# A change to a kernel

A Trainium2 kernel in raw Bass. Each change is traced through the code before it is run; then its result is given, and at the end why.

## The inputs

From the reference program:

~~~python
D_MODEL = 1024
BATCH = 1
SEQ = 512
DEPTH = 1
CHUNK = 64
N_META = 16
Q_BLOCK = 128
HEAD_DIM = 64
H_SB = 8
H_DIFF = 4
D_SB = H_SB * HEAD_DIM
D_DIFF = H_DIFF * 2 * HEAD_DIM
D_MIX = D_SB + D_DIFF
D_IN = 3 * D_SB + 3 * D_DIFF
N_BUCKETS = 32
MAX_DISTANCE = 128
N_EXPERTS = 32
TOP_K = 4
D_FF = D_MODEL
SWIGLU_ALPHA = 1.702
SWIGLU_LIMIT = 7.0
EXPERT_BLOCK = 128
NORM_EPS = 1e-6
SUBLN_EPS = 1e-5
NEG_BIG = -1e30
kernel_name = "hymba_stickbreak_diffattn_gptoss_moe"
_drawn_inputs = setup_inputs
def setup_inputs(seed: int = 0) -> dict:
    key = jax.random.key(seed)
    ks = jax.random.split(key, 20)
    f32 = jnp.float32
    nrm = lambda k, shape, s: jax.random.normal(k, shape, f32) * s
    return {
        "x": nrm(ks[0], (BATCH, SEQ, D_MODEL), 1.0),
        "meta_tokens": nrm(ks[1], (N_META, D_MODEL), 1.0),
        "rel_bias": nrm(ks[2], (N_BUCKETS, H_DIFF), 0.3),
        "attn_norm": 1.0 + nrm(ks[3], (DEPTH, D_MODEL), 0.02),
        "w_in": nrm(ks[4], (DEPTH, D_MODEL, D_IN), D_MODEL ** -0.5),
        "w_out": nrm(ks[5], (DEPTH, D_MIX, D_MODEL), D_MIX ** -0.5),
        "lambda_q1": nrm(ks[6], (DEPTH, HEAD_DIM), 0.1),
        "lambda_k1": nrm(ks[7], (DEPTH, HEAD_DIM), 0.1),
        "lambda_q2": nrm(ks[8], (DEPTH, HEAD_DIM), 0.1),
        "lambda_k2": nrm(ks[9], (DEPTH, HEAD_DIM), 0.1),
        "subln_gain": 1.0 + nrm(ks[10], (DEPTH, 2 * HEAD_DIM), 0.02),
        "ffn_norm": 1.0 + nrm(ks[11], (DEPTH, D_MODEL), 0.02),
        "w_router": nrm(ks[12], (DEPTH, D_MODEL, N_EXPERTS), D_MODEL ** -0.5),
        "b_router": nrm(ks[13], (DEPTH, N_EXPERTS), 0.01),
        "w1": nrm(ks[14], (DEPTH, N_EXPERTS, D_MODEL, 2 * D_FF), D_MODEL ** -0.5),
        "b1": nrm(ks[15], (DEPTH, N_EXPERTS, 2 * D_FF), 0.01),
        "w2": nrm(ks[16], (DEPTH, N_EXPERTS, D_FF, D_MODEL), D_FF ** -0.5),
        "b2": nrm(ks[17], (DEPTH, N_EXPERTS, D_MODEL), 0.01),
        "final_norm": 1.0 + nrm(ks[18], (D_MODEL,), 0.02),
    }
def setup_inputs(seed=0):
    import zlib
    import numpy as np
    out = dict(_drawn_inputs(seed))
    spreads = {}
    factors = {'lambda_k2': 4.229, 'b1': 8.0, 'b2': 8.0, 'final_norm': 2.905}
    for name, (base, spread) in spreads.items():
        noise = np.random.default_rng([zlib.crc32(name.encode()), seed]).standard_normal(out[name].shape)
        drawn = base * np.exp(spread * noise) if base else spread * noise
        out[name] = __import__('jax').numpy.asarray(drawn.astype(out[name].dtype))
    for name, factor in factors.items():
        out[name] = (out[name] * factor).astype(out[name].dtype)
    return out
~~~

## The kernel

This version passes the check below. Parts that the changes do not touch are left out, as marked.

~~~python
import numpy as np
import concourse.bass as bass
from concourse import mybir
from contextlib import ExitStack
F32 = mybir.dt.float32
BF16 = mybir.dt.bfloat16
I32 = mybir.dt.int32
U32 = mybir.dt.uint32
ACT = mybir.ActivationFunctionType
ALU = mybir.AluOpType
AX = mybir.AxisListType
P = 128
D = 1024
KT = D // P
T = 512
TT = T // P
META = 16
NKEY = META + T
HD = 64
HS, HF = 8, 4
NE, TOPK = 32, 4
SLOTS = 32
Q = P // SLOTS
QD = D // Q
# ... lines 25 to 28 left out
CH = 8192
# ... lines 30 to 33 left out
ROUNDS = HS
REL0 = NKEY - 1
NREL = 656
NEG, FAR = -1e30, 3e38
# ... lines 38 to 54 left out
def shape_constants():
# ... lines 56 to 69 left out
    spare = Q * T + np.arange(P)
    a[:, C_D] = np.arange(P) // SLOTS - spare
    a[:, C_B] = spare
    a[:, C_R] = T + np.arange(P) % SLOTS
# ... lines 74 to 87 left out
        self.eng, self.sem, self.n = eng, sem, 0
# ... lines 89 to 92 left out
def build(nc, I, out):
    ctx = ExitStack()
    with ctx:
        def sb(name, shape, dt=F32):
            return ctx.enter_context(nc.sbuf_tensor("sb_" + name, shape, dt))
# ... lines 98 to 105 stand in the diff
        def slot(i):
            return arena[:, i * CH:(i + 1) * CH].rearrange("p (h k n) -> p h k n", h=2, k=KT)
        def w1t(par):
            return arena[:, 3 * par * CH:(3 * par + 2) * CH].rearrange("p (k n) -> p k n", k=KT)
        def w2t(par):
            return arena[:, (3 * par + 2) * CH:(3 * par + 3) * CH].rearrange("p (k n) -> p k n", k=KT)
        stick = arena[:, 0:CH]
# ... lines 113 to 117 left out
        assert o + 14 * P <= CH
        dif = arena[:, CH:2 * CH]
        scb = [dif[:, 2 * i * NKEY:2 * (i + 1) * NKEY].rearrange("p (s n) -> p s n", s=2) for i in range(4)]
        ofs = 8 * NKEY
        aTb = [dif[:, ofs + i * 5 * P:ofs + (i + 1) * 5 * P].rearrange("p (b q) -> p b q", b=5)
               for i in range(2)]
        ofs += 10 * P
        oflat = dif[:, ofs:ofs + HF * TT * P]
        oall = oflat.rearrange("p (u d) -> p u d", d=P)
        ofs += HF * TT * P
        nmd, rsd, rid = (dif[:, ofs + i * 16:ofs + (i + 1) * 16].rearrange("p (b s) -> p b s", b=4)
                         for i in range(3))
# ... lines 130 to 135 stand in the diff
        fsq = arena[:, 5 * D:9 * D].rearrange("p (t d) -> p t d", t=TT)
        fg = arena[:, 9 * D:13 * D].rearrange("p (t d) -> p t d", t=TT)
        wo = slot(2)
        o = 3 * CH
        qs = arena[:, o:o + 4 * T].rearrange("p (f q) -> p f q", f=4)
        o += 4 * T
        qd = arena[:, o:o + 4 * T].rearrange("p (f q) -> p f q", f=4)
# ... lines 143 to 154 stand in the diff
        v = vreg.rearrange("p (t d) -> p t d", t=5)
        o += 5 * D
        bias = arena[:, o:o + HF * NKEY].rearrange("p (h c) -> p h c", h=HF)
        bchunk = arena[0:NE, o:o + D]
        mid = arena[0:NE, o + D:o + D + D // 2].bitcast(BF16)
        o += HF * NKEY
        left = arena[:, o:6 * CH]
        gain = vreg[:, 0:D]
        stage = [vreg[:, D:2 * D], vreg[:, 2 * D:3 * D]]
        stT = [vreg[:, (3 + i) * D:(4 + i) * D].rearrange("p (k n) -> p k n", k=KT) for i in range(2)]
        mx = vreg[0:META, 3 * D:4 * D]
        wr = left[:, 0:KT * NE].rearrange("p (k e) -> p k e", k=KT)
# ... lines 167 to 177 left out
        def turned(o):
            return work[:, o:o + QD].rearrange("p (j n) -> p j n", j=2)
        def pairs(rows, j):
            return rows.rearrange("p (n j) -> p j n", j=2)[:, j, :]
        xg = [work[:, 0:QD], work[:, QD:2 * QD]]
        xT = turned(2 * QD)
        gat = [work[:, 3 * QD:4 * QD], work[:, 4 * QD:5 * QD]]
        actT = turned(5 * QD)
        yb = [work[b * SLOTS:(b + 1) * SLOTS, 6 * QD:10 * QD] for b in range(2)]
# ... lines 187 to 218 left out
        ball = sb("ball", [P, 3 * D], BF16)
# ... lines 220 to 224 left out
        selb = sb("selb", [P, 2, SLOTS], BF16)
# ... lines 226 to 233 left out
        gidx = sb("gidx", [P, 2], I32)
# ... lines 235 to 237 left out
        ss, rs, rinv, ntop = sm[:, 0:5], sm[:, 5:13], sm[:, 13:18], sm[:, 18:19]
        gcol, nlam, lsum, tot = sm[:, 22:23], sm[:, 23:24], sm[:, 24:26], sm[:, 26:27]
        nm, nx, ny, eps6, eps5 = sm[:, 29:33], sm[:, 33:34], sm[:, 34:35], sm[:, 35:36], sm[:, 38:39]
        ones1 = sm[:, 39:40]
        nx5, ny5 = sm[:, 40:45], sm[:, 45:50]
        PS = ctx.enter_context(nc.psum_tensor("PS", [P, 8, 512], F32))
        PF = PS[:, :, :].rearrange("p b n -> p (b n)")
# ... lines 245 to 251 stand in the diff
        rinv_ready, eps_ready = sem("rinv_ready"), sem("eps_ready")
        tr_done, nT_ready = sem("tr_done"), sem("nT_ready")
# ... lines 254 to 265 stand in the diff
        op_done, h_ready, hsq_done, xf_ready = sem("op_done"), sem("h_ready"), sem("hsq_done"), sem("xf_ready")
        xf_out = [sem(f"xf_out{t}") for t in range(TT)]
        h_out, xfT_done, xfT_ready = sem("h_out"), sem("xfT_done"), sem("xfT_ready")
        lg_done, e4_in, e4_ready, msk_ready = sem("lg_done"), sem("e4_in"), sem("e4_ready"), sem("msk_ready")
        rank_done, nb_ready, bs_done, cmp_ready = sem("rank_done"), sem("nb_ready"), sem("bs_done"), sem("cmp_ready")
# ... lines 271 to 275 left out
        w1_full = [[sem(f"w1_full{par}{c}") for c in range(4)] for par in range(2)]
# ... lines 277 to 279 left out
        xg_in = [sem("xg_in0"), sem("xg_in1")]
# ... lines 281 to 284 left out
        actT_done, actT_ready, y_ready, y_out = sem("actT_done"), sem("actT_ready"), sem("y_ready"), sem("y_out")
        acc_in, fin_sq, fin_ready, out_out = sem("acc_in"), sem("fin_sq"), sem("fin_ready"), sem("out_out")
        fin_gain, fin_root, fin_odd = sem("fin_gain"), sem("fin_root"), sem("fin_odd")
        units = [(g, i) for g in range(3) for i in range(5 if g == 2 else 4)]
        units += [(g, i) for i in range(4) for g in (3, 4, 5)] + [(5, 4)]
        is_q = [g in (0, 3) for g, _ in units]
        EARLY = 8
        banks = [(2 * (u % 4), 2 * (u % 4) + 1) if g == 1 else (2 * (u % 4),)
                 for u, (g, _) in enumerate(units[:EARLY])]
        banks += [(3,), (4,), (5,), (3,), (4,)]
        banks += [(5,), (3, 4), (5,), (3,), (4, 5), (3,)] * 2 + [(4,)]
        PSTEPS = KT * (len(units) - EARLY)
        def evicted(u):
            return sum(is_q[:u + 1]) if is_q[u] else u + 1 - sum(is_q[:u + 1])
        def before_in_banks(u):
            return max((x for x in range(u) if set(banks[x]) & set(banks[u])), default=None)
# ... lines 301 to 306 stand in the diff
            return I["w1"][e, c * QD:(c + 1) * QD, :].rearrange("(p j) n -> p j n", j=2)
        def w2v(e, c):
            return I["w2"][e, 2 * c * QD:2 * (c + 1) * QD, :].rearrange("(c p j) n -> p c j n", c=2, j=2)
        def w2d(par, c):
            return w2t(par)[:, 4 * c:4 * c + 4, :].rearrange("p (c j) n -> p c j n", j=2)
        @block.sync
        def _(sp):
            sp.dma_start(mx, I["meta_tokens"]).then_inc(meta_in, 16)
            sp.dma_start(gain, I["attn_norm"].to_broadcast([P, D])).then_inc(gain_in, 16)
            for t in range(TT):
                sp.dma_start(h[:, t, :], I["x"][t * P:(t + 1) * P, :]).then_inc(x_in[t], 16)
            sp.dma_start(gcol, I["subln_gain"].rearrange("a p -> p a")).then_inc(lam_in, 16)
            for j, n in enumerate(("lambda_q1", "lambda_k1", "lambda_q2", "lambda_k2")):
                sp.dma_start(lamv[:, j, :], I[n].to_broadcast([P, HD])).then_inc(lam_in, 16)
            for g in range(6):
                sp.dma_start(slot(g // 2)[:, g % 2], I["w_in"][:, g * 512:(g + 1) * 512]
                             .rearrange("(k p) n -> p k n", p=P)).then_inc(w_in_full[g], 16)
            sp.wait_ge(brow_ready, 2)
            sp.dma_start(btab.ap(), brow.unsqueeze(1).to_broadcast([HF, P, NREL])).then_inc(btab_out, 16)
            sp.wait_ge(btab_out, 16)
# ... lines 327 to 368 stand in the diff
                for par in range(2):
                    e = sp.value_load(order[0:1, bass.ds(2 * i + par, 1)], min_val=0, max_val=NE - 1)
                    last = sp.value_load(btabi[0:1, bass.ds(2 * i + (par - 2), 1)], min_val=1, max_val=MAXBLK)
                    for c in range(4):
                        sp.wait_ge(w1_read, 4 * last + c)
                        sp.dma_start(w1t(par)[:, 2 * c:2 * c + 2, :],
                                     I["w1"][bass.ds(e, 1), c * QD:(c + 1) * QD, :]
                                     .rearrange("e (p j) n -> p (e j) n", j=2)).then_inc(w1_full[par][c], 16)
                    for c in range(2):
                        sp.wait_ge(w2_read if c == 0 else y_done, last)
                        sp.dma_start(w2d(par, c),
                                     I["w2"][bass.ds(e, 1), 2 * c * QD:2 * (c + 1) * QD, :]
# ... lines 381 to 383 left out
            sp.dma_start(fgain, I["final_norm"].to_broadcast([P, D])).then_inc(acc_in, 16)
            sp.wait_ge(y_out, nb * 16)
            for t in range(TT):
                sp.dma_start(fh[:, t, :], acc[t * P:(t + 1) * P, :]).then_inc(x_in[t], 16)
# ... lines 388 to 392 left out
        def _(pool):
            step = Steps(pool, pool_step)
            pool.dma_start(cstage, I["cb"]).then_inc(cb_in, 16)
            zero = Steps(pool, zeros_ready)
            zero(nc.gpsimd.memset(arena[:, 3 * CH + 8 * T:3 * CH + 8 * T + 2 * ZW], 0.0))
# ... lines 398 to 404 left out
            for c in range(3):
                src = I["b1"][:, c * D:(c + 1) * D] if c < 2 else I["b2"]
                pool.dma_start(bchunk, src).then_inc(bch_in, 16)
                pool.wait_ge(bch_in, 16 * (c + 1))
                cols = slice(c * D, (c + 1) * D)
# ... lines 410 to 418 left out
            nc.gpsimd.memset(bias[0:HD, :, NKEY - HD:NKEY], -NEG).then_inc(masked, 1)
            pool.wait_ge(masked, 1)
            pool.wait_ge(proj_done, EARLY)
            zero(nc.gpsimd.memset(wTm, 0.0))
# ... lines 423 to 455 stand in the diff
            with pool.Fori(0, MAXBLK // 2) as i:
                for b in range(2):
                    g = 2 * i + (1 + b)
                    with pool.If(g < nb):
# ... lines 460 to 462 left out
                        pool.wait_ge(y_out, g * 16)
# ... lines 464 to 466 left out
            pool.wait_ge(xg_in[0], (nb + 5) // 2 * 16)
            pool.wait_ge(xg_in[1], (nb + 4) // 2 * 16)
            pool.wait_ge(y_out, nb * 16)
        @block.scalar
        def _(act):
            step = Steps(act, act_step)
            def rsqrt(src, y, n, eps):
                rows = slice(0, src.shape[0])
                step(nc.scalar.activation(y, src, ACT.Ln, scale=1.0 / n, bias=eps[rows]))
                act.activation(y, y, ACT.Exp, scale=-0.5).then_inc(rinv_ready, 1)
            act.preload_act_table_set("natural_log_exp_and_others")
            act.dma_start(ca[:, :], I["ca"]).then_inc(ca_in, 16)
            act.dma_start(ct, I["ct"]).then_inc(ca_in, 16)
            act.dma_start(hot, I["hot"]).then_inc(hot_in, 16)
            act.dma_start(rs[0:NE, 0:HF], I["rel_bias"]).then_inc(hot_in, 16)
            srcs = [mx] + [h[:, t, :] for t in range(TT)]
            def nT_copy(i):
                act.wait_ge(tr_done, i + 1)
                s = 2 * (i % 4)
                rows = META if i == 0 else P
                c0 = 0 if i == 0 else META + (i - 1) * P
                act.activation(nT[:, :, c0:c0 + rows].rearrange("p (b k) n -> p b k n", b=2),
                               PS[:, s:s + 2, :].rearrange("p b (k n) -> p b k n", k=4)[:, :, :, 0:rows],
                               ACT.Copy).then_inc(nT_ready, 1)
            act.wait_ge(eps_ready, 3)
            for i in range(5):
                rows = META if i == 0 else P
                act.wait_ge(meta_in if i == 0 else x_in[i - 1], 16)
                if i == 4:
                    act.wait_ge(ss_done, 1)
                act.activation(PS[0:rows, 2 * (i % 4):2 * (i % 4) + 2, :],
                               srcs[i].rearrange("p (b n) -> p b n", b=2), ACT.Square,
                               accum_out=ss[0:rows, i:i + 1]).then_inc(ss_done, 1)
# ... lines 500 to 503 left out
            def query_copies(u0, u1):
                for u in range(u0, u1):
# ... lines 506 to 508 left out
                    act.wait_ge(proj_done, u + 1)
                    if g == 0:
                        act.activation(qs[:, f, :], PS[:, banks[u][0], :], ACT.Copy).then_inc(q_ready, 1)
# ... lines 512 to 522 left out
            def stick_stay(r):
                act.wait_ge(z_done, 2 * r + 2)
                if r >= 1:
                    act.wait_ge(scan_done, r)
# ... lines 527 to 537 left out
            for r in range(ROUNDS):
# ... lines 539 to 544 left out
                act.activation(wTx[:, 0:4, :], turned(5 * r), ACT.Copy).then_inc(wa_ready, 1)
# ... lines 546 to 550 left out
                act.activation(wTx[:, 4:6, :], turned(5 * r + 1)[:, 0:2, :], ACT.Copy).then_inc(wa_ready, 1)
                upto = EARLY + place_of(r, 3) // KT
# ... lines 553 to 557 left out
                act.activation(wTm[0:META, :, :], turned(5 * r + 3)[0:META, :, :], ACT.Copy).then_inc(wa_ready, 1)
                act.wait_ge(pv_done, r + 1)
                low, high = sorted(HALVES[r % 2])
                act.activation(qs[:, r // 2, :].rearrange("p (t q) -> p t q", q=P)[:, low:high + 1:high - low, :],
                               turned(5 * r + 4)[:, 0:2, :], ACT.Copy).then_inc(stick_ready, 1)
            query_copies(done, len(units))
            def diff_exp(i):
                w = META + P * (i % TT + 1)
                act.wait_ge(sc_ready, 2 * i + 2)
                for s in range(2):
                    sc = scb[i % 4][:, s, 0:w]
                    act.activation(sc, sc, ACT.Exp, scale=-1.0, bias=nmd[:, i % 4, s:s + 1],
                                   accum_out=rsd[:, i % 4, s:s + 1]).then_inc(p_ready, 1)
            def diff_copies(i):
                t = i % TT
                act.wait_ge(aT_done, i + 1)
                act.activation(aTb[i % 2][:, 0:t + 1, :],
                               PS[:, 4, 0:(t + 1) * P].rearrange("p (b q) -> p b q", q=P),
                               ACT.Copy).then_inc(aTx_ready, 1)
            def diff_squares(i):
                act.wait_ge(o_kept, i + 1)
                if i >= 1:
# ... lines 580 to 585 stand in the diff
                diff_copies(i)
                if i + 3 < HF * TT:
                    diff_exp(i + 3)
                diff_squares(i)
            act.wait_ge(osq_done, HF * TT)
            rsqrt(ssd, rinvd, 2 * HD, eps5)
            def token_norm(t):
                act.wait_ge(h_ready, 2 * (t + 1))
# ... lines 594 to 600 stand in the diff
            for t in range(TT):
                if t == 0:
                    token_norm(0)
                act.wait_ge(xfT_done, t + 1)
                if t >= 2:
                    act.wait_ge(lg_done, t - 1)
                act.activation(stT[t % 2].rearrange("p (b k) n -> p b k n", b=2),
                               PS[:, 4:6, :].rearrange("p b (k n) -> p b k n", k=4),
                               ACT.Copy).then_inc(xfT_ready, 1)
# ... lines 610 to 612 left out
                act.activation(e4, v8[:, 0:TOPK], ACT.Exp, bias=ntop[:, 0:1], accum_out=tot)\
                    .then_inc(e4_ready, 1)
            def xT_copy(n, b):
                act.wait_ge(xT_done, n + 1)
                act.activation(xT, PS[:, 7, 0:QD].rearrange("p (j n) -> p j n", j=2), ACT.Copy)\
                    .then_inc(xT_ready, 1)
            def sigmoid(n, b):
                act.wait_ge(gat_ready, n + 1)
                act.activation(PS[:, 2 + b, 0:QD], gat[b], ACT.Sigmoid, scale=HID_ALPHA).then_inc(sig_ready, 1)
# ... lines 622 to 626 left out
            with act.Fori(0, (MAXBLK + 1) // 2) as i:
                for b in range(2):
                    g = 2 * i + b
                    with act.If(g < nb):
                        act.preload_act_table(ACT.Sigmoid)
                        act.wait_ge(actT_done, g + 1)
                        act.activation(actT, PS[:, 6, 0:QD].rearrange("p (j n) -> p j n", j=2), ACT.Copy)\
# ... lines 634 to 640 left out
            for u in (0, 2):
                for t in (u, u + 1):
                    act.wait_ge(x_in[t], 48)
                    act.activation(fsq[:, t, :], fh[:, t, :], ACT.Square, accum_out=ss[:, t:t + 1]).then_inc(fin_sq, 1)
# ... lines 645 to 651 left out
        def _(dve):
# ... lines 653 to 655 left out
            nc.vector.memset(ss, 1.0).then_inc(eps_ready, 1)
            nc.vector.memset(tot, 1.0).then_inc(w1_read, 3)
            def rsqrt(src, y, n, eps, ready, count):
                rows = slice(0, src.shape[0])
# ... lines 660 to 678 left out
            for i in range(5):
                rows = META if i == 0 else P
# ... lines 681 to 684 left out
                nc.vector.scalar_tensor_tensor(stage[i % 2][0:rows, :], srcs[i], rinv[0:rows, i:i + 1],
                                               gain[0:rows, :], ALU.mult, ALU.mult).then_inc(xn_done, 1)
# ... lines 687 to 690 left out
            dve.wait_ge(lam_in, 80)
# ... lines 692 to 694 left out
            nc.vector.tensor_scalar(gcol, gcol, 1.0 - LAMBDA_INIT, None, ALU.mult).then_inc(lam_exp, 1)
            def kept_copies(u0, u1):
                for u in range(u0, u1):
# ... lines 698 to 700 left out
                    dve.wait_ge(proj_done, u + 1)
# ... lines 702 to 708 left out
                    if f == 4:
# ... lines 710 to 713 left out
                        nc.vector.tensor_copy(v[0:META, 4, c0 + 3 * P:c0 + 4 * P],
                                              PS[96:96 + META, b, 0:P]).then_inc(kv_ready, 1)
# ... lines 716 to 724 left out
            def stick_weights(r):
# ... lines 726 to 728 left out
                nc.vector.tensor_tensor_scan(pref[:, 0:ZW][:, ::-1], ub[:, ::-1], zmask[r % 2][:, ::-1], 1.0,
                                             ALU.mult, ALU.max).then_inc(scan_done, 1)
                dve.wait_ge(scan_done, r + 1)
# ... lines 732 to 736 left out
            for r in range(ROUNDS):
                upto = EARLY + place_of(r, 0) // KT
                kept_copies(done, upto)
                done = upto
                if r + 1 < ROUNDS:
                    stick_weights(r + 1)
                upto = EARLY + place_of(r, 2) // KT
# ... lines 744 to 748 left out
            kept_copies(done, len(units))
            def scores(i):
                hh, t, c = i // TT, i % TT, i % 4
                w = META + P * (t + 1)
                lo = w - P * TT if w > 512 else 0
                dve.wait_ge(sc_done, 2 * i + 2)
                if i == 0:
                    dve.wait_ge(masked, 1)
                if i >= 4:
                    dve.wait_ge(aT_done, i - 3)
# ... lines 759 to 767 stand in the diff
                for s in range(2):
                    nc.vector.tensor_tensor_reduce(
                        scb[c][:, s, lo:w], PS[:, n + s, 0:w - lo], bt[:, lo:w], 1.0,
                        nmd[:, c, 2 + s:3 + s] if lo else FAR,
                        ALU.add, ALU.min, nmd[:, c, s:s + 1]).then_inc(sc_ready, 1)
            def difference(i):
                w = META + P * (i % TT + 1)
# ... lines 775 to 777 left out
                p0, p1 = scb[c][:, 0, 0:w], scb[c][:, 1, 0:w]
                step(nc.vector.tensor_scalar(rid[:, c, 2:3], rid[:, c, 1:2], rsd[:, c, 0:1], nlam,
                                             ALU.mult, ALU.mult))
                nc.vector.scalar_tensor_tensor(p0, p1, rid[:, c, 2:3], p0, ALU.mult, ALU.add)\
                    .then_inc(a_ready, 1)
            def meta_copy(i):
                dve.wait_ge(aT_done, i + 1)
                if i == 0:
                    dve.wait_ge(zeros_ready, 12)
                nc.vector.tensor_copy(aTb[i % 2][0:META, 4, :], PS[0:META, 6 + i % 2, 0:P])\
                    .then_inc(aTm_ready, 1)
            def keep(i):
# ... lines 790 to 795 stand in the diff
            scores(2)
            for i in range(HF * TT):
                if i + 1 < HF * TT:
                    difference(i + 1)
                meta_copy(i)
# ... lines 801 to 806 stand in the diff
                o4 = oall[:, hh * TT:(hh + 1) * TT, :]
# ... lines 808 to 827 stand in the diff
                if t + 1 < TT:
                    token_rows(t + 1)
                dve.wait_ge(lg_done, t + 1)
                if t == 0:
                    dve.wait_ge(rout_in, 32)
                step(nc.vector.tensor_tensor(lg, PS[:, 6, 0:NE], br, ALU.add))
# ... lines 834 to 839 left out
                step(nc.vector.tensor_reduce(gr, oh.rearrange("p k e -> p e k"), AX.X, ALU.add))
# ... lines 841 to 845 left out
                step(nc.vector.tensor_reduce(gd, ohg.rearrange("p k e -> p e k"), AX.X, ALU.add))
# ... lines 847 to 856 left out
            for t in range(TT):
                step(nc.vector.scalar_tensor_tensor(rk[:, t, :], PS[:, 6, 64 + t * NE:64 + (t + 1) * NE], 1.0,
                                                    msk[:, t, :], ALU.add, ALU.mult))
# ... lines 860 to 874 left out
            step(nc.vector.scalar_tensor_tensor(junk, PS[0:NE, 7, 0:NE], code, onesf, ALU.is_lt, ALU.mult,
                                                accum_out=rank))
            step(nc.vector.scalar_tensor_tensor(junk, ie0, rank, ct[0:NE, T_PL:T_PL + NE], ALU.is_equal, ALU.mult,
                                                accum_out=place))
# ... lines 879 to 900 left out
            def selector(n, b):
                nc.vector.tensor_scalar(selb[:, b, :], ca[:, C_EXP:C_EXP + 1].to_broadcast([P, SLOTS]),
                                        egf[:, bass.ds(n, 1)], None, ALU.is_equal).then_inc(sel_ready, 1)
# ... lines 904 to 915 left out
            def slot_rows(n, b, r):
                if not (isinstance(r, int) and r == 0):
                    dve.wait_ge(xg_in[b], r * 16)
# ... lines 919 to 923 left out
                nc.vector.tensor_scalar(c6[:, 7:8], c6[:, 5:6], ca[:, C_D:C_D + 1], ca[:, C_B:C_B + 1],
                                        ALU.mult, ALU.add).then_inc(list_step, 1)
                nc.vector.tensor_scalar(c6[:, 8:9], c6[:, 5:6], ca[:, C_R:C_R + 1], ca[:, C_R:C_R + 1],
                                        ALU.mult, ALU.subtract).then_inc(list_step, 1)
                nc.vector.tensor_scalar(gates[:, bass.ds(n, 1)], c6[:, 0:1], c6[:, 1:2], c6[:, 2:3],
                                        ALU.add, ALU.add).then_inc(list_step, 1)
# ... lines 930 to 934 left out
            def hidden(n, b):
# ... lines 936 to 940 left out
                nc.vector.tensor_tensor(gat[b], gat[b], PS[:, 2 + b, 0:QD], ALU.mult).then_inc(hid_step, 1)
                dve.wait_ge(hid_step, 2 * n + 2)
                nc.vector.scalar_tensor_tensor(gat[b], lin, 1.0, gat[b], ALU.add, ALU.mult).then_inc(act_ready, 1)
            def outputs(n, b):
                dve.wait_ge(y_done, n + 1)
                dve.wait_ge(added, n + 1)
                for c in range(Q):
                    rows = slice(c * SLOTS, (c + 1) * SLOTS)
                    nc.vector.tensor_scalar(yb[b][:, c * QD:(c + 1) * QD], PS[rows, 4, 0:QD],
                                            gates[rows, bass.ds(n, 1)], None, ALU.mult).then_inc(y_ready, 1)
                nc.vector.tensor_copy(sidc[:, b:b + 1], sidx[:, bass.ds(n, 1)]).then_inc(y_ready, 1)
# ... lines 952 to 978 left out
            for u in (0, 2):
                for t in (u, u + 1):
                    dve.wait_ge(x_in[t], 48)
                    nc.vector.tensor_tensor(fg[:, t, :], fh[:, t, :], fgain, ALU.mult).then_inc(fin_gain, 1)
            for u in (0, 2):
# ... lines 984 to 986 left out
                nc.vector.tensor_scalar(nx5[:, 4:5], rinv[:, u:u + 1], 1.0, None, ALU.mult).then_inc(fin_root, 1)
# ... lines 988 to 990 left out
        def _(pe):
            mm = nc.tensor.matmul
            pe.wait_ge(consts_ready, 2)
            for i in range(5):
                rows = META if i == 0 else P
# ... lines 996 to 1002 left out
            pe.wait_ge(hot_in, 32)
# ... lines 1004 to 1008 left out
            def project(k0, k1):
                for i in range(k0, k1):
# ... lines 1011 to 1036 left out
                    if k == KT - 1:
                        last.then_inc(proj_done, 1)
            def stick_scores(r):
# ... lines 1040 to 1043 left out
                def part(s, high, sem=None):
                    rows = slice(s * HD, (s + 1) * HD)
# ... lines 1046 to 1053 left out
                part(0, True).then_inc(zlo_done, 1)
                part(1, False)
                part(0, False).then_inc(z_done, 1)
                pe.wait_ge(zlo_done, r + 1)
                part(1, True).then_inc(z_done, 1)
# ... lines 1059 to 1073 left out
            def turn_second(r):
                if r >= 1:
                    pe.wait_ge(stick_ready, r)
# ... lines 1077 to 1090 left out
            def stick_values(r):
                pe.wait_ge(wd_ready, r + 1)
                pe.wait_ge(wa_ready, 3 * r + 3)
                if r == 0:
                    pe.wait_ge(kv_ready, evicted(units.index((2, 4))))
                f, tiles = r // 2, HALVES[r % 2]
                ring = 6 + (5 * r + 4) % 2
                for i, t in enumerate(tiles):
                    col = P * sorted(tiles).index(t)
                    for b in range(t + 2):
                        for s in range(2):
                            hh = 2 * f + s
# ... lines 1103 to 1110 left out
            pos = KT * EARLY + FIRST_SCORES
# ... lines 1112 to 1114 left out
            for r in range(ROUNDS):
                for j in range(6):
                    to = KT * EARLY + place_of(r, j)
                    project(pos, to)
                    pos = to
                    if j == 0 and r + 1 < ROUNDS:
# ... lines 1121 to 1131 left out
            project(pos, KT * len(units))
            pe.wait_ge(kv_ready, sum(not q for q in is_q))
            pe.wait_ge(q_ready, sum(is_q))
            def diff_scores(i):
                hh, t, b0 = i // TT, i % TT, 2 * (i % 2)
                w = META + P * (t + 1)
                lo = w - P * TT if w > 512 else 0
                if i < 2:
                    pe.wait_ge(sg_ready, 2 * ROUNDS)
                else:
                    pe.wait_ge(sc_ready, 2 * i - 2)
# ... lines 1143 to 1153 stand in the diff
                last.then_inc(sc_done, 1)
            def diff_values(i):
                t = i % TT
                pe.wait_ge(a_ready, i + 1)
                if i < 2:
                    pe.wait_ge(stick_ready, ROUNDS)
                else:
                    pe.wait_ge(o_kept, i - 1)
                a = scb[i % 4][:, 0, :]
                for b in range(t + 1):
                    nc.tensor.transpose(PS[:, 4, b * P:(b + 1) * P],
                                        a[:, META + b * P:META + (b + 1) * P], ident)
                nc.tensor.transpose(PS[0:META, 6 + i % 2, 0:P], a[:, 0:META], ident)\
                    .then_inc(aT_done, 1)
            def diff_product(i):
                hh, t = i // TT, i % TT
                pe.wait_ge(aTx_ready, i + 1)
                pe.wait_ge(aTm_ready, i + 1)
                for j, b in enumerate([*range(t + 1), 4]):
# ... lines 1173 to 1178 stand in the diff
            for i in range(HF * TT):
# ... lines 1180 to 1208 stand in the diff
                    pe.wait_ge(xfT_ready, t)
                for k in range(KT):
                    last = nc.tensor.transpose(PS[:, 4 + k // 4, (k % 4) * P:(k % 4) * P + P],
                                               stage[t % 2][:, k * P:(k + 1) * P], ident)
                last.then_inc(xfT_done, 1)
            def logits(t):
                pe.wait_ge(xfT_ready, t + 1)
                if t == 0:
                    pe.wait_ge(rout_in, 32)
                else:
                    pe.wait_ge(e4_in, t)
                for k in range(KT):
                    last = mm(PS[:, 6, 0:NE], stT[t % 2][:, k, :], wr[:, k, :], start=k == 0, stop=k == KT - 1)
# ... lines 1222 to 1230 left out
            for t in range(TT):
                dst = PS[:, 6, 64 + t * NE:64 + (t + 1) * NE]
                for t2 in range(t):
                    mm(dst, onesb, msk[:, t2, :], start=t2 == 0, stop=False)
                last = mm(dst, strib, msk[:, t, :], start=t == 0, stop=True)
            last.then_inc(rank_done, 1)
            for t in range(TT):
                last = mm(PS[0:NE, 7, 0:1], msk[:, t, :], onesb[:, 0:1], start=t == 0, stop=t == TT - 1)
            last.then_inc(rank_done, 1)
            pe.wait_ge(code_ready, 1)
            mm(PS[0:NE, 7, 0:NE], onesf, keyd, start=True, stop=True).then_inc(codes_done, 1)
            pe.wait_ge(place_ready, 1)
            mm(PS[0:NE, 7, 0:NE], onesf, keyd, start=True, stop=True).then_inc(places_done, 1)
            pe.wait_ge(nb_ready, 1)
            mm(PS[0:NE, 7, 0:2], later, nb2, start=True, stop=True).then_inc(bs_done, 1)
# ... lines 1246 to 1250 left out
            mm(PS[0:1, 4, NE:2 * NE], ee[:, 0:1], at, start=True, stop=True).then_inc(tab_done, 1)
            def turn_x(n, b, r):
                pe.wait_ge(xg_in[b], r * 16 + 16)
# ... lines 1254 to 1269 left out
            def up(g, at_place, par, b):
                w = w1t(par).rearrange("p k (a c n) -> p k a c n", a=2, c=Q)
                for k in range(KT):
                    if k % 2 == 0:
                        pe.wait_ge(w1_full[par][k // 2], (at_place // 2) * 16 + 16)
# ... lines 1275 to 1361 left out
~~~

## The check

Each version is built for the chip and then run in the instruction-level simulator with its race detector on. The run must end, and the outputs must be finite and agree with the reference within bounds. A version can fail by a data race, a semaphore race, a deadlock, NaN or inf, wrong values, a read of memory that it has not written, or a refusal by the build. The simulator fills memory that was never written with NaN and refuses most reads of bytes that still belong to an earlier tile.

## Change 1, to the kernel above

~~~diff
--- before.py
+++ after.py
@@ -98,8 +98,8 @@
         def sem(name):
             return ctx.enter_context(nc.semaphore(name))
         btab = nc.dram_tensor("btab", [HF, P, NREL], F32, kind="Internal")
-        xfd = nc.dram_tensor("xfd", [Q * T, QD], F32, kind="Internal").ap()
-        acc = nc.dram_tensor("accd", [T, D], F32, kind="Internal").ap()
+        xfd = nc.dram_tensor("xfd", [Q * T + P, QD], F32, kind="Internal").ap()
+        acc = nc.dram_tensor("accd", [T + SLOTS, D], F32, kind="Internal").ap()
         def token_tile(table, t):
             return table[Q * P * t:Q * P * (t + 1), :].rearrange("(p c) n -> p (c n)", c=Q)
         arena = sb("arena", [P, 6 * CH])
@@ -130,6 +130,8 @@
         ofs += 48
         ssd, rinvd, nxd, nyd = (dif[:, ofs + i * HF * TT:ofs + (i + 1) * HF * TT] for i in range(4))
         ofs += 4 * HF * TT
+        losc = dif[:, ofs:ofs + 2 * HF * META]
+        ofs += 2 * HF * META
         assert ofs <= CH
         fgain = arena[:, 0:D]
         fh = arena[:, D:5 * D].rearrange("p (t d) -> p t d", t=TT)
@@ -143,12 +145,13 @@
         o += 4 * T
         zmask = [arena[:, o + i * ZW:o + (i + 1) * ZW] for i in range(2)]
         assert o + 2 * ZW <= 4 * CH
+        res = arena[:, 4 * CH - TT * D:4 * CH].rearrange("p (t d) -> p t d", t=TT)
         o = 4 * CH
         h = arena[:, o:o + TT * D].rearrange("p (t d) -> p t d", t=TT)
         kT = arena[:, o:o + KT * NKEY].rearrange("p (f n) -> p f n", f=KT)
         o += KT * NKEY
         nT = arena[:, o:o + KT * NKEY].rearrange("p (k n) -> p k n", k=KT)
-        mixT = arena[:, o:o + KT * T].rearrange("p (k n) -> p k n", k=KT)
+        mixT = arena[:, o:o + HF * T].rearrange("p (k n) -> p k n", k=HF)
         cstage = arena[:, o:o + NCB]
         o += KT * NKEY
         vreg = arena[:, o:o + 5 * D]
@@ -245,7 +248,8 @@
         ca_in, cb_in, gain_in, meta_in = sem("ca_in"), sem("cb_in"), sem("gain_in"), sem("meta_in")
         x_in = [sem(f"x_in{t}") for t in range(TT)]
         w_in_full = [sem(f"w_in_full{g}") for g in range(6)]
-        wo_full, hot_in, lam_in, rout_in = sem("wo_full"), sem("hot_in"), sem("lam_in"), sem("rout_in")
+        wo_full = [sem(f"wo_full{n}") for n in range(2)]
+        hot_in, lam_in, rout_in = sem("hot_in"), sem("lam_in"), sem("rout_in")
         btab_out, bias_in, bch_in = sem("btab_out"), sem("bias_in"), sem("bch_in")
         pool_step, dve_step, act_step = sem("pool_step"), sem("dve_step"), sem("act_step")
         consts_ready, ss_done, xn_done = sem("consts_ready"), sem("ss_done"), sem("xn_done")
@@ -254,12 +258,13 @@
         brow_mm, brow_ready, ball_ready = sem("brow_mm"), sem("brow_ready"), sem("ball_ready")
         zeros_ready, masked = sem("zeros_ready"), sem("masked")
         proj_done, q_ready, kv_ready = sem("proj_done"), sem("q_ready"), sem("kv_ready")
-        z_done, zlo_done, mix_kept = sem("z_done"), sem("zlo_done"), sem("mix_kept")
+        z_done, zlo_done = sem("z_done"), sem("zlo_done")
         u_ready, sg_ready, scan_done, w_ready = sem("u_ready"), sem("sg_ready"), sem("scan_done"), sem("w_ready")
         tp_done, wa_ready, wd_ready = sem("tp_done"), sem("wa_ready"), sem("wd_ready")
         pv_done, stick_ready = sem("pv_done"), sem("stick_ready")
         lam_exp = sem("lam_exp")
-        lo_done = sem("lo_done")
+        lo_done, lo_ready = sem("lo_done"), sem("lo_ready")
+        half_done, half_kept = sem("half_done"), sem("half_kept")
         sc_done, sc_ready, p_ready, a_ready = sem("sc_done"), sem("sc_ready"), sem("p_ready"), sem("a_ready")
         aT_done, aTx_ready, aTm_ready, o_done = sem("aT_done"), sem("aTx_ready"), sem("aTm_ready"), sem("o_done")
         osq_done, o_kept, on_ready, oT_done, diff_ready = sem("osq_done"), sem("o_kept"), sem("on_ready"), sem("oT_done"), sem("diff_ready")
@@ -301,6 +306,7 @@
         def place_of(r, j):
             return min(28 + (5 * (6 * r + j) + 1) // 2, PSTEPS)
         FIRST_SCORES = 20
+        FILL = 2
         MT = (1, 2, 3, 4)
         block = ctx.enter_context(nc.Block())
         def w1v(e, c):
@@ -327,42 +333,49 @@
             sp.wait_ge(ball_ready, 1)
             sp.dma_start(bias, bass.AP(btab, REL0 - META - (T - P), [[NREL - 1, P], [P * NREL, HF], [1, NKEY]]))\
                 .then_inc(bias_in, 16)
+            def wo_load(n):
+                sp.dma_start(wo[:, n], I["w_out"][:, n * 512:(n + 1) * 512]
+                             .rearrange("(k p) n -> p k n", p=P)).then_inc(wo_full[n], 16)
+            def w1_load(e, c):
+                sp.dma_start(w1t(e)[:, 2 * c:2 * c + 2, :], w1v(e, c)).then_inc(w1_full[e][c], 16)
             sp.wait_ge(proj_done, len(units))
-            for n in range(2):
-                sp.dma_start(wo[:, n], I["w_out"][:, n * 512:(n + 1) * 512]
-                             .rearrange("(k p) n -> p k n", p=P)).then_inc(wo_full, 16)
+            wo_load(0)
+            sp.wait_ge(scan_done, ROUNDS)
+            for t in range(TT):
+                sp.dma_start(res[:, t, :], I["x"][t * P:(t + 1) * P, :]).then_inc(x_in[t], 16)
+            wo_load(1)
             sp.wait_ge(stick_ready, ROUNDS)
             for c in range(2):
-                sp.dma_start(w1t(0)[:, 2 * c:2 * c + 2, :], w1v(0, c)).then_inc(w1_full[0][c], 16)
+                w1_load(0, c)
             sp.dma_start(wr, I["w_router"].rearrange("(k p) e -> p k e", p=P)).then_inc(rout_in, 16)
             sp.dma_start(br, I["b_router"].to_broadcast([P, NE])).then_inc(rout_in, 16)
-            sp.wait_ge(sc_done, 2 * HF * TT)
-            for t in range(TT):
-                sp.dma_start(h[:, t, :], I["x"][t * P:(t + 1) * P, :]).then_inc(x_in[t], 16)
             sp.wait_ge(o_done, HF * TT)
             sp.dma_start(gain, I["ffn_norm"].to_broadcast([P, D])).then_inc(gain_in, 16)
             sp.wait_ge(oT_done, HF)
             for c in range(2, 4):
-                sp.dma_start(w1t(0)[:, 2 * c:2 * c + 2, :], w1v(0, c)).then_inc(w1_full[0][c], 16)
-            sp.wait_ge(mix_kept, 1)
-            for c in range(2):
-                sp.dma_start(w1t(1)[:, 2 * c:2 * c + 2, :], w1v(1, c)).then_inc(w1_full[1][c], 16)
+                w1_load(0, c)
+            sp.wait_ge(half_kept, 2 * TT)
+            sp.wait_ge(sc_done, 2 * HF * TT)
+            w1_load(1, 0)
+            w1_load(1, 2)
             for t in range(TT):
                 sp.wait_ge(h_ready, 2 * (t + 1))
                 sp.dma_start(acc[t * P:(t + 1) * P, :],
-                             h[:, t, :]).then_inc(h_out, 16)
+                             res[:, t, :]).then_inc(h_out, 16)
                 sp.wait_ge(xf_ready, t + 1)
                 sp.dma_start(token_tile(xfd, t),
                              stage[t % 2]).then_inc(xf_out[t], 16)
+            sp.dma_start(acc[T:T + SLOTS, :], res[0:SLOTS, 0, :]).then_inc(h_out, 16)
+            sp.dma_start(xfd[Q * T:Q * T + P, :], stage[1][:, 0:QD]).then_inc(xf_out[TT - 1], 16)
             for c in range(2):
                 sp.dma_start(w2d(0, c), w2v(0, c)).then_inc(w2_full[0][c], 16)
-            sp.wait_ge(h_out, 16 * TT)
+            sp.wait_ge(h_out, 16 * (TT + 1))
             for t in range(TT):
-                sp.wait_ge(xf_out[t], 16)
+                sp.wait_ge(xf_out[t], 32 if t == TT - 1 else 16)
             sp.wait_ge(tab_ready, 1)
             sp.wait_ge(xg_in[0], 16)
-            for c in range(2, 4):
-                sp.dma_start(w1t(1)[:, 2 * c:2 * c + 2, :], w1v(1, c)).then_inc(w1_full[1][c], 16)
+            w1_load(1, 1)
+            w1_load(1, 3)
             for c in range(2):
                 sp.dma_start(w2d(1, c), w2v(1, c)).then_inc(w2_full[1][c], 16)
             with sp.Fori(1, NE // 2) as i:
@@ -423,33 +436,30 @@
             pool.wait_ge(proj_done, len(units))
             for i in range(2):
                 zero(nc.gpsimd.memset(aTb[i][:, 4, :], 0.0))
-            pool.wait_ge(stick_ready, ROUNDS)
-            nc.gpsimd.tensor_copy(mixT[:, 0:4, :], qs).then_inc(mix_kept, 1)
             def gather(n, b):
                 if not (isinstance(n, int) and n == 0):
                     pool.wait_ge(gather_turn, n)
                 pool.wait_ge(list_ready, n + 1)
                 nc.gpsimd.tensor_tensor(sm[:, 36:37], ones1, ones1, ALU.mult).then_inc(gather_turn, 1)
-                pool.indirect_dma_start(out=xg[b], out_offset=None, in_=xfd, bounds_check=Q * T - 1,
-                                        oob_is_err=False, in_offset=bass.IndirectOffsetOnAxis(
-                                            ap=gidx[:, b:b + 1], axis=0)).then_inc(xg_in[b], 16)
+                pool.indirect_dma_start(out=xg[b], out_offset=None, in_=xfd, in_offset=bass.IndirectOffsetOnAxis(
+                    ap=gidx[:, b:b + 1], axis=0)).then_inc(xg_in[b], 16)
             def scatter(n, b):
                 pool.wait_ge(scatter_turn, n + 1)
                 pool.wait_ge(y_ready, 5 * n + 5)
                 nc.gpsimd.tensor_tensor(sm[:, 37:38], ones1, ones1, ALU.mult).then_inc(scatter_turn, 1)
                 pool.indirect_dma_start(out=acc, out_offset=bass.IndirectOffsetOnAxis(
                     ap=sidc[0:SLOTS, b:b + 1], axis=0), in_=yb[b], in_offset=None,
-                    bounds_check=T - 1, oob_is_err=False, compute_op=ALU.add).then_inc(y_out, 16)
+                    compute_op=ALU.add).then_inc(y_out, 16)
             pool.wait_ge(tab_ready, 1)
             nb = pool.value_load(btabi[0:1, NE - 1:NE], min_val=1, max_val=MAXBLK)
             for t in range(TT):
-                pool.wait_ge(xf_out[t], 16)
+                pool.wait_ge(xf_out[t], 32 if t == TT - 1 else 16)
             gather(0, 0)
             gather(1, 1)
             for n in (2, 3, 4):
                 pool.wait_ge(xT_done, n - 1)
                 gather(n, n % 2)
-            pool.wait_ge(h_out, 16 * TT)
+            pool.wait_ge(h_out, 16 * (TT + 1))
             nc.gpsimd.tensor_tensor(sm[:, 37:38], ones1, ones1, ALU.mult).then_inc(scatter_turn, 1)
             nc.gpsimd.tensor_tensor(sm[:, 21:22], ones1, ones1, ALU.mult).then_inc(added, 2)
             scatter(0, 0)
@@ -580,6 +590,8 @@
                     act.wait_ge(osq_done, i)
                 act.activation(osq, oall[:, i, :], ACT.Square,
                                accum_out=ssd[:, i:i + 1]).then_inc(osq_done, 1)
+            act.wait_ge(lo_done, 2)
+            act.activation(losc, PS[:, 5, 0:2 * HF * META], ACT.Copy).then_inc(lo_ready, 1)
             for i in range(3):
                 diff_exp(i)
             for i in range(HF * TT):
@@ -594,7 +606,7 @@
                 if t >= 2:
                     act.wait_ge(xfT_done, t - 1)
                     act.wait_ge(xf_out[t - 2], 16)
-                act.activation(stage[t % 2], h[:, t, :], ACT.Square, accum_out=ss[:, t:t + 1])\
+                act.activation(stage[t % 2], res[:, t, :], ACT.Square, accum_out=ss[:, t:t + 1])\
                     .then_inc(hsq_done, 1)
                 act.wait_ge(hsq_done, t + 1)
                 rsqrt(ss[:, t:t + 1], rinv[:, t:t + 1], D, eps6)
@@ -759,9 +771,12 @@
                 bt = bias[:, hh, NKEY - w:NKEY]
                 n = 2 * (i % 2)
                 if lo:
+                    if hh == 0:
+                        dve.wait_ge(lo_ready, 1)
                     for s in range(2):
                         nc.vector.tensor_tensor_reduce(
-                            scb[c][:, s, 0:lo], PS[:, 5, s * META:(s + 1) * META], bt[:, 0:lo], 1.0, FAR,
+                            scb[c][:, s, 0:lo], losc[:, (s * HF + hh) * META:(s * HF + hh + 1) * META], bt[:, 0:lo],
+                            1.0, FAR,
                             ALU.add, ALU.min, nmd[:, c, 2 + s:3 + s]).then_inc(dve_step, 1)
                         step.n += 1
                     dve.wait_ge(dve_step, step.n)
@@ -790,6 +805,12 @@
                 dve.wait_ge(o_done, i + 1)
                 nc.vector.tensor_scalar(oall[:, i, :], PS[:, 6 + i % 2, 0:P], rid[:, i % 4, 0:1], None, ALU.mult)\
                     .then_inc(o_kept, 1)
+            def half_rows(m):
+                t, n = m % TT, m // TT
+                dve.wait_ge(half_done, m + 1)
+                dve.wait_ge(x_in[t], 32)
+                part = res[:, t, n * 512:(n + 1) * 512]
+                nc.vector.tensor_tensor(part, PS[:, 5, :], part, ALU.add).then_inc(half_kept, 1)
             scores(0)
             scores(1)
             difference(0)
@@ -801,6 +822,8 @@
                 if i + 3 < HF * TT:
                     scores(i + 3)
                 keep(i)
+                if i >= FILL and (i - FILL) % 2 == 1:
+                    half_rows((i - FILL) // 2)
             rsqrt_units(ssd, rinvd, nxd, nyd, 2 * HD, 1e-5, rinv_ready, 2)
             dve.wait_ge(o_kept, HF * TT)
             for hh in range(HF):
@@ -808,20 +831,21 @@
                 nc.vector.tensor_tensor(
                     o4, o4, rinvd[:, hh * TT:(hh + 1) * TT].unsqueeze(2).to_broadcast([P, TT, P]),
                     ALU.mult).then_inc(on_ready, 1)
+            half_rows(2 * TT - 1)
+            dve.wait_ge(half_kept, 2 * TT)
             for hh in range(HF):
                 dve.wait_ge(oT_done, hh + 1)
-                nc.vector.tensor_scalar(mixT[:, 4 + hh, :], PS[:, 4 + hh, :], gcol, None, ALU.mult)\
+                nc.vector.tensor_scalar(mixT[:, hh, :], PS[:, 4 + hh, :], gcol, None, ALU.mult)\
                     .then_inc(diff_ready, 1)
             def token_rows(t):
                 for n in range(2):
                     dve.wait_ge(op_done, 2 * t + n + 1)
-                    dve.wait_ge(x_in[t], 32)
-                    nc.vector.tensor_tensor(h[:, t, n * 512:(n + 1) * 512], PS[:, (2 * t + n) % 4, :],
-                                            h[:, t, n * 512:(n + 1) * 512], ALU.add).then_inc(h_ready, 1)
+                    nc.vector.tensor_tensor(res[:, t, n * 512:(n + 1) * 512], PS[:, (2 * t + n) % 4, :],
+                                            res[:, t, n * 512:(n + 1) * 512], ALU.add).then_inc(h_ready, 1)
                 rsqrt(ss[:, t:t + 1], rinv[:, t:t + 1], D, 1e-6, rinv_ready, 2 + t + 1)
                 if t == 0:
                     dve.wait_ge(gain_in, 32)
-                nc.vector.scalar_tensor_tensor(stage[t % 2], h[:, t, :], rinv[:, t:t + 1], gain,
+                nc.vector.scalar_tensor_tensor(stage[t % 2], res[:, t, :], rinv[:, t:t + 1], gain,
                                                ALU.mult, ALU.mult).then_inc(xf_ready, 1)
             token_rows(0)
             for t in range(TT):
@@ -1143,11 +1167,6 @@
                 for s in range(2):
                     rows = slice(s * HD, (s + 1) * HD)
                     qh = qd[rows, hh, t * P:(t + 1) * P]
-                    if lo:
-                        if s == 1:
-                            pe.wait_ge(lo_done, 2 * hh + 1)
-                        mm(PS[:, 5, s * META:(s + 1) * META], qh, kT[rows, 4 + hh, 0:lo],
-                           start=True, stop=True).then_inc(lo_done, 1)
                     last = mm(PS[:, b0 + s, 0:w - lo], qh, kT[rows, 4 + hh, lo:w], start=True, stop=True)
                     if s == 0:
                         last.then_inc(sc_done, 1)
@@ -1173,6 +1192,30 @@
                     last = mm(PS[:, 6 + i % 2, 0:P], aTb[i % 2][:, b, :],
                               v[:, b, 512 + hh * P:512 + (hh + 1) * P], start=j == 0, stop=b == 4)
                 last.then_inc(o_done, 1)
+            def diff_far_scores():
+                for s in range(2):
+                    rows = slice(s * HD, (s + 1) * HD)
+                    if s == 1:
+                        pe.wait_ge(lo_done, 1)
+                    for hh in range(HF):
+                        last = mm(PS[:, 5, (s * HF + hh) * META:(s * HF + hh + 1) * META],
+                                  qd[rows, hh, (TT - 1) * P:TT * P], kT[rows, 4 + hh, 0:META],
+                                  start=True, stop=True, skip_group_check=True)
+                    last.then_inc(lo_done, 1)
+            def out_half(m, k0, k1):
+                t, n = m % TT, m // TT
+                if k0 == 0:
+                    if t == 0:
+                        pe.wait_ge(wo_full[n], 16)
+                    if m == 0:
+                        pe.wait_ge(lo_ready, 1)
+                    else:
+                        pe.wait_ge(half_kept, m)
+                for k in range(k0, k1):
+                    last = mm(PS[:, 5, :], qs[:, k, t * P:(t + 1) * P], wo[:, n, k, :], start=k == 0, stop=k == 3)
+                if k1 == 4:
+                    last.then_inc(half_done, 1)
+            diff_far_scores()
             diff_scores(0)
             diff_scores(1)
             diff_scores(2)
@@ -1180,29 +1223,33 @@
                 diff_values(i)
                 if i + 3 < HF * TT:
                     diff_scores(i + 3)
+                if i >= FILL:
+                    k = 2 * ((i - FILL) % 2)
+                    out_half((i - FILL) // 2, k, k + 2)
                 diff_product(i)
-            def out_part(u, k0, k1):
-                t, n = u // 2, u % 2
-                for k in range(k0, k1):
-                    last = mm(PS[:, u % 4, :], mixT[:, k, t * P:(t + 1) * P], wo[:, n, k, :],
-                              start=k == 0, stop=k == KT - 1)
-                return last
+            out_half(2 * TT - 1, 0, 4)
             def out_tile(t):
                 for u in (2 * t, 2 * t + 1):
                     if u >= 4:
                         pe.wait_ge(h_ready, u - 3)
-                    out_part(u, 4 if u < 4 else 0, KT).then_inc(op_done, 1)
-            pe.wait_ge(wo_full, 32)
-            pe.wait_ge(mix_kept, 1)
-            pe.wait_ge(sc_ready, 2 * HF * TT)
-            for u in range(4):
-                out_part(u, 0, 4)
+                    n = u % 2
+                    for k in range(HF):
+                        last = mm(PS[:, u % 4, :], mixT[:, k, t * P:(t + 1) * P], wo[:, n, 4 + k, :],
+                                  start=k == 0, stop=k == HF - 1)
+                    last.then_inc(op_done, 1)
             for hh in range(HF):
                 pe.wait_ge(on_ready, hh + 1)
+                if hh == 0:
+                    pe.wait_ge(aTx_ready, HF * TT)
+                if hh == 1:
+                    pe.wait_ge(half_kept, 2 * TT)
+                if hh == 2:
+                    pe.wait_ge(o_kept, HF * TT)
                 for t in range(TT):
                     last = nc.tensor.transpose(PS[:, 4 + hh, t * P:(t + 1) * P], oall[:, hh * TT + t, :], ident)
                 last.then_inc(oT_done, 1)
             pe.wait_ge(diff_ready, HF)
+            pe.wait_ge(sc_ready, 2 * HF * TT)
             def turn_tokens(t):
                 pe.wait_ge(xf_ready, t + 1)
                 if t >= 1:
~~~

### Trace

1. The hunks, in order.
 - DRAM: `xfd` grows to Q*T+P = 2176 rows, `acc` to T+SLOTS = 544.
 - `losc` is new in `dif`: 128 columns.
 - `res` is arena columns 28672 to 32768, and `mixT` shrinks to HF*T = 2048 columns.
 - Semaphores: `wo_full` becomes a list; `lo_ready`, `half_done`, `half_kept` are added; `mix_kept` goes.
 - SP: x is reloaded into `res` after `scan_done`; `w1t(1)` chunks load as 0, 2 early and 1, 3 late; two spare-row DMAs are added.
 - Pool: the copy of `qs` to `mixT` goes, and so do the bounds checks.
 - ACT: it copies bank 5 to `losc`, and squares `res`.
 - DVE: far scores come from `losc`; `half_rows` is added; `token_rows` works on `res`.
 - PE: `diff_far_scores` and `out_half` use bank 5; the four `out_tile` matmuls use only the differential half.

2. Space for `losc`. With NKEY = 528, `ofs` is 8*528 = 4224, +1280 = 5504, +2048 = 7552, +48 = 7600, +64 = 7664, +128 = 7792. That is below CH = 8192, so the assert holds. The same bytes held w_in slot 1; ACT writes them after `lo_done` 2, and PE issues those matmuls after the last projection. That order closes it.

3. Does `res` overwrite something live? `qs` is 24576 to 26624 and `qd` ends at 28672, so `res` starts exactly at `zmask`. The load waits `sp.wait_ge(scan_done, ROUNDS)`, and scan r increments `scan_done` once, so all eight scans that read `zmask[r % 2]` are over. The rest of `stick_weights` and `stick_stay` is partly left out; no other printed line reads `zmask` after setup.

4. `x_in[t]` counts 16, 32, 48. The second load cannot begin until projection and stick scans are done, long after the waits for 16. `half_rows` waits 32 and the final phase 48. No wait can be met by the wrong increment.

5. Far scores in bank 5. Before `diff_far_scores`, PE waits for all `kv_ready` and `q_ready`, so every projection in banks 3 to 5 has been evicted. It no longer follows the `sg_ready` wait of `diff_scores(0)`. Could stick scores sit in bank 5? Projections use 3, 4, 5 throughout the rounds and the rings 6 and 7, which leaves 0 to 2 for z.
 Heads s = 0 and s = 1 use row tiles 0-63 and 64-127 in one bank. The Trainium skill's PSUM page says different row tiles may not access one bank together. `pe.wait_ge(lo_done, 1)` before s = 1 separates them. Each group is one matmul with `start=True`, so clearing the bank's bits loses no sum.

6. Offsets: write (s*HF+hh)*META, read `losc[:, (s * HF + hh) * META:...]`: equal. Only t = 3 has w = 528, lo = 16, and the queries are `(TT - 1) * P`. DVE waits `lo_ready` at hh == 0 (i = 3); later reads follow on the same engine. Both inputs and the output are SBUF.

7. `out_half` by hand. i = 2: m = 0, k 0-1, waits `wo_full[0]` and `lo_ready`. i = 3: m = 0, k 2-3, `half_done` = 1. i = 10: m = 4, n = 1, t = 0, waits `wo_full[1]` and `half_kept` 4. i = 15: m = 6 ends, and m = 7 comes after the loop. Between the two parts of a group PE writes banks 0-4, 6, 7 only, so no other start clears bank 5. `qs` is complete: `diff_values(0)` waited `stick_ready` ROUNDS earlier on PE.

8. DVE side: i = 3 gives m = 0, i = 15 gives m = 6, then m = 7. Is there a cycle? PE at i = 4 needs `half_kept` 1 from DVE iteration 3, whose `scores(6)` needs PE's i = 3 `diff_scores(6)`, whose `keep(3)` needs `diff_product(3)`, and whose `half_rows(0)` needs `half_done` 1 from PE i = 3. All lie in earlier PE work. A middle trip, PE i = 10, needs `half_kept` 4 from DVE i = 9 in the same way. At the tail `out_half(7)` needs `half_kept` 7 from DVE i = 15, which needs nothing of PE later than `diff_product(15)`. `wo_full` and x depend on SP waits met before the differential loop. No cycle.

9. Transposes of `oall`. hh 0, bank 4: `aTx_ready` 16 covers ACT's reads. hh 1, bank 5: `half_kept` 8; DVE reaches `half_rows(7)` after its `on_ready` loop, which needs nothing from `oT_done`. Banks 6, 7: `o_kept` 16, issued after `meta_copy`. Banks 0-3 are then guarded by `sc_ready` 32 before `out_tile`.

10. Sum: `half_rows` puts x + stick·wo[0:4] in `res`; `dve.wait_ge(half_kept, 2 * TT)` precedes `token_rows`, which adds mixT·wo[4:8]. Row order matches: old `mixT[:, 0:4]` was `qs`. The values agree with the old sum up to rounding.

11. `w1t(1)` chunks span 4096 columns: chunk 0 is `qs`/`qd`, 1 is `res`, 2 is 32768 to 36864, 3 is 36864 to 40960. `half_kept` 8 and `sc_done` 32 release `qs`, `qd`, `kT` for chunks 0 and 2. `mixT` begins at 36992, beyond chunk 2. Chunks 1 and 3 wait `h_out` 80, so DMA reads of `res` have landed; ACT and DVE reads of it precede `xf_ready`. Consumers wait each `w1_full[par][k // 2]` separately, so order does not matter. Old `h` has no printed late reader.
 `w1t(0)` chunks 2 and 3 cover `dif` with `losc`; `oT_done` 4 follows every read through `on_ready`.

12. Spare rows. Invalid gather entries give C_B = 2048 + p, at most 2175 < 2176; scatter gives T + p % 32, at most 543 < 544, distinct over 32 slots. The final index arithmetic is left out, but `C_D`, `C_B`, `C_R` with a flag of 0 or 1 give these. Who writes them first? `xfd` 2048-2175 comes from `stage[1][:, 0:QD]` (128 x 256, token tile 3), `acc` 512-543 from `res[0:SLOTS, 0, :]`. SP and Pool wait 32 on `xf_out[3]` and 80 on `h_out`. The printed waits for 16 on `xf_out` elsewhere touch only indices 0 and 1.
 Successive scatters now share spare rows, and accumulating DMAs must not overlap, as the skill's DMA page warns; `pool.wait_ge(y_out, g * 16)` serializes the printed loop's, as repeated tokens already demanded. The first scatter follows `h_out`.

13. Removed Pool waits: `stick_ready` went with the copy; later Pool work waits `tab_ready` and `xf_out`. `mix_kept` has no remaining printed waiter.

14. Weighing: no fault was found. The riskiest new access is the early x load over `zmask`, closed by `scan_done` ROUNDS as far as printed; next is bank 5's hand-over, closed by `lo_ready`, `half_done` and `half_kept`. The residual doubt lies in unseen stick lines and index arithmetic. The forecast is a pass.

Verdict before the run: it passes the check (chance of passing: 87 in 100).

### Result

The version passed the check. It also gave the right result on a Trainium2 chip.

## Why change 1 passed

A near version failed with a semaphore race:

~~~text
SemaphoreRace: PE (I-3129) waits for semaphore $114 wo_full >= 16, which can be met by SP (I-75) (incremented it to 16) and also by SP (I-81) (incremented it to 32): on hardware the wait may pass after either.
~~~

From that version to this one:

~~~diff
--- before.py
+++ after.py
@@ -249,5 +249,6 @@
         x_in = [sem(f"x_in{t}") for t in range(TT)]
         w_in_full = [sem(f"w_in_full{g}") for g in range(6)]
-        wo_full, hot_in, lam_in, rout_in = sem("wo_full"), sem("hot_in"), sem("lam_in"), sem("rout_in")
+        wo_full = [sem(f"wo_full{n}") for n in range(2)]
+        hot_in, lam_in, rout_in = sem("hot_in"), sem("lam_in"), sem("rout_in")
         btab_out, bias_in, bch_in = sem("btab_out"), sem("bias_in"), sem("bch_in")
         pool_step, dve_step, act_step = sem("pool_step"), sem("dve_step"), sem("act_step")
@@ -335,5 +336,5 @@
             def wo_load(n):
                 sp.dma_start(wo[:, n], I["w_out"][:, n * 512:(n + 1) * 512]
-                             .rearrange("(k p) n -> p k n", p=P)).then_inc(wo_full, 16)
+                             .rearrange("(k p) n -> p k n", p=P)).then_inc(wo_full[n], 16)
             def w1_load(e, c):
                 sp.dma_start(w1t(e)[:, 2 * c:2 * c + 2, :], w1v(e, c)).then_inc(w1_full[e][c], 16)
@@ -1195,5 +1196,6 @@
                 for s in range(2):
                     rows = slice(s * HD, (s + 1) * HD)
-                    pe.wait_ge(lo_done, s)
+                    if s == 1:
+                        pe.wait_ge(lo_done, 1)
                     for hh in range(HF):
                         last = mm(PS[:, 5, (s * HF + hh) * META:(s * HF + hh + 1) * META],
@@ -1205,5 +1207,5 @@
                 if k0 == 0:
                     if t == 0:
-                        pe.wait_ge(wo_full, 16 * (n + 1))
+                        pe.wait_ge(wo_full[n], 16)
                     if m == 0:
                         pe.wait_ge(lo_ready, 1)
~~~

The place most easily broken is the hand-over of `wo` to `out_half`. The two `wo_load` calls are two DMAs, now issued apart, and PE consumes half `n` from `m = n * TT` on. This version gives each half its own semaphore: the load ends in `.then_inc(wo_full[n], 16)` and the reader says `pe.wait_ge(wo_full[n], 16)` at t == 0, so each wait has a single DMA that can meet it.

The near version kept one `wo_full` and waited `16 * (n + 1)`. Its message names PE's wait `wo_full >= 16`, which SP's I-75 and I-81 can both meet. These are the loads of halves 0 and 1, which are that semaphore's only two printed increments. SP does not wait for the first load before issuing the second, and the Trainium skill's DMA page says a wait on a semaphore shared by two DMAs in flight can pass early, because the later DMA's engines fill the count. PE could then multiply by a half of `wo` that has not landed.

The kernel before the change also used one `wo_full`, but its only printed wait was `pe.wait_ge(wo_full, 32)`, the full sum of both loads, which needs both. Splitting the wait is what made it necessary to have separate semaphores, or to order the second load after the first load or after the wait for 16.

The trace in hindsight. Step 7 meets the deciding lines, "waits `wo_full[0]`" and "waits `wo_full[1]`", but only in passing: step 8 uses them for deadlock, and step 14 ranks `zmask` and bank 5 as the risks, so the single-writer property of each wait was not argued.

Step 7 is right that "PE writes banks 0-4, 6, 7 only" between the two parts of a group: `diff_product` and `diff_values` write 6, 7 and 4, while `diff_scores` uses `b0 = 2 * (i % 2)`, so 0 to 3, and bank 5 is untouched.

Steps 3, 5 and 12 rested partly on left-out lines; the result settles those doubts for this check: the early x load over `zmask`, bank 5 free of stick scores, and the spare-row indices within bounds.

To carry over. When one wait for the total of several DMAs is split into a wait per part, check that each part has its own semaphore, or that each later DMA is ordered after the DMAs that the smaller wait counts or after that wait, since on a shared one a later DMA ordered after neither can meet the smaller count.
